# A change to a kernel

A Trainium2 kernel in Tile. Each change is traced through the code before it is run; then its result is given, and at the end why.

## The reference

~~~python
import jax, jax.numpy as jnp
from jax import lax
import numpy as np
D_MODEL = 2048
BATCH = 1
SEQ = 1024
DEPTH = 1
D_MIX = D_MODEL
D_A = D_MIX // 2
CHUNK = 128
A_GROUPS = 8
A_GROUP_W = D_A // A_GROUPS
D_B = D_MIX - D_A
HEAD_DIM = 64
N_Q_HEADS = D_B // HEAD_DIM
N_KV_HEADS = 4
Q_PER_KV = N_Q_HEADS // N_KV_HEADS
D_KV = N_KV_HEADS * HEAD_DIM
WINDOW = 128
BLOCK = WINDOW
ROPE_THETA = 10000.0
NORM_EPS = 1e-5
SPLIT_SIZES = (D_A, D_A, D_A, D_B, D_KV, D_KV, D_B)
D_IN = sum(SPLIT_SIZES)
kernel_name = "hymba_gmlp_swa_sink_adaln"
def rms_norm(x, g):
    xf = x.astype(jnp.float32)
    y = xf * lax.rsqrt(jnp.mean(xf * xf, axis=-1, keepdims=True) + NORM_EPS)
    return (y * g.astype(jnp.float32)).astype(x.dtype)
def layer_norm(x, g, b):
    xf = x.astype(jnp.float32)
    mu = jnp.mean(xf, axis=-1, keepdims=True)
    xc = xf - mu
    var = jnp.mean(xc * xc, axis=-1, keepdims=True)
    y = xc * lax.rsqrt(var + NORM_EPS)
    return (y * g.astype(jnp.float32) + b.astype(jnp.float32)).astype(x.dtype)
def modulate(h, shift, scale):
    return h * (1.0 + scale[:, None, :]) + shift[:, None, :]
def rope_tables(seq, dtype):
    inv_freq = ROPE_THETA ** (-jnp.arange(0, HEAD_DIM, 2, dtype=jnp.float32) / HEAD_DIM)
    ang = jnp.arange(seq, dtype=jnp.float32)[:, None] * inv_freq[None, :]
    return jnp.cos(ang).astype(dtype), jnp.sin(ang).astype(dtype)
def apply_rope(x, cos, sin):
    x1, x2 = jnp.split(x, 2, axis=-1)
    c = cos[None, :, None, :]
    s = sin[None, :, None, :]
    return jnp.concatenate([x1 * c - x2 * s, x2 * c + x1 * s], axis=-1)
def chunked_spatial_gating(u, v, ln_g, ln_b, w_s, b_s):
    bsz, seq, _ = v.shape
    n_chunks = seq // CHUNK
    v = layer_norm(v, ln_g, ln_b)
    vg = v.reshape(bsz, n_chunks, CHUNK, A_GROUPS, A_GROUP_W)
    w = w_s * jnp.tril(jnp.ones((CHUNK, CHUNK), w_s.dtype))[None]
    s = jnp.einsum('gts,bcsgd->bctgd', w, vg) + b_s.T[None, None, :, :, None]
    return u * s.reshape(bsz, seq, D_A)
def sliding_window_sink_attention(q, k, v, sinks):
    bsz, seq = q.shape[0], q.shape[1]
    nb = seq // BLOCK
    qb = q.reshape(bsz, nb, BLOCK, N_KV_HEADS, Q_PER_KV, HEAD_DIM)
    kb = k.reshape(bsz, nb, BLOCK, N_KV_HEADS, HEAD_DIM)
    vb = v.reshape(bsz, nb, BLOCK, N_KV_HEADS, HEAD_DIM)
    pad = ((0, 0), (1, 0), (0, 0), (0, 0), (0, 0))
    k_band = jnp.concatenate([jnp.pad(kb, pad)[:, :-1], kb], axis=2)
    v_band = jnp.concatenate([jnp.pad(vb, pad)[:, :-1], vb], axis=2)
    scale = HEAD_DIM ** -0.5
    scores = jnp.einsum('bnqkgd,bnjkd->bnkgqj', qb, k_band).astype(jnp.float32) * scale
    blk = jnp.arange(nb)[:, None]
    qpos = blk * BLOCK + jnp.arange(BLOCK)[None, :]
    kpos = (blk - 1) * BLOCK + jnp.arange(2 * BLOCK)[None, :]
    rel = qpos[:, :, None] - kpos[:, None, :]
    valid = (rel >= 0) & (rel < WINDOW) & (kpos[:, None, :] >= 0)
    scores = jnp.where(valid[None, :, None, None, :, :], scores, -jnp.inf)
    sink = sinks.astype(jnp.float32).reshape(N_KV_HEADS, Q_PER_KV)[None, None, :, :, None, None]
    m = jnp.maximum(jnp.max(scores, axis=-1, keepdims=True), sink)
    p = jnp.exp(scores - m)
    denom = jnp.sum(p, axis=-1, keepdims=True) + jnp.exp(sink - m)
    probs = (p / denom).astype(v.dtype)
    out = jnp.einsum('bnkgqj,bnjkd->bnqkgd', probs, v_band)
    return out.reshape(bsz, seq, N_Q_HEADS * HEAD_DIM)
def setup_inputs(seed: int = 0) -> dict:
    key = jax.random.key(seed)
    ks = jax.random.split(key, 16)
    f32 = jnp.float32
    ada_std = 0.2 * D_MODEL ** -0.5
    return {
        "x": jax.random.normal(ks[0], (BATCH, SEQ, D_MODEL), f32),
        "c": jax.random.normal(ks[1], (BATCH, D_MODEL), f32),
        "w_ada": jax.random.normal(ks[2], (DEPTH, D_MODEL, 3 * D_MODEL), f32) * ada_std,
        "b_ada": jax.random.normal(ks[3], (DEPTH, 3 * D_MODEL), f32) * 0.02,
        "norm_g": 1.0 + 0.02 * jax.random.normal(ks[4], (DEPTH, D_MODEL), f32),
        "w_in": jax.random.normal(ks[5], (DEPTH, D_MODEL, D_IN), f32) * D_MODEL ** -0.5,
        "ln_v_g": 1.0 + 0.02 * jax.random.normal(ks[6], (DEPTH, D_A), f32),
        "ln_v_b": 0.02 * jax.random.normal(ks[7], (DEPTH, D_A), f32),
        "w_spatial": jax.random.normal(ks[8], (DEPTH, A_GROUPS, CHUNK, CHUNK), f32) * (0.5 * CHUNK ** -0.5),
        "b_spatial": 1.0 + 0.02 * jax.random.normal(ks[9], (DEPTH, A_GROUPS, CHUNK), f32),
        "sinks": 0.5 * jax.random.normal(ks[10], (DEPTH, N_Q_HEADS), f32),
        "w_out": jax.random.normal(ks[11], (DEPTH, D_MIX, D_MODEL), f32) * D_MIX ** -0.5,
        "w_ada_final": jax.random.normal(ks[12], (D_MODEL, 2 * D_MODEL), f32) * ada_std,
        "b_ada_final": jax.random.normal(ks[13], (2 * D_MODEL,), f32) * 0.02,
        "final_norm_g": 1.0 + 0.02 * jax.random.normal(ks[14], (D_MODEL,), f32),
    }
def reference(x, c, w_ada, b_ada, norm_g, w_in, ln_v_g, ln_v_b, w_spatial, b_spatial,
              sinks, w_out, w_ada_final, b_ada_final, final_norm_g):
    bsz, seq, _ = x.shape
    c_act = jax.nn.silu(c)
    cos, sin = rope_tables(seq, x.dtype)
    offs = np.cumsum((0,) + SPLIT_SIZES)[:-1].tolist()[1:]
    for l in range(DEPTH):
        mod = c_act @ w_ada[l] + b_ada[l]
        shift, scale, gate = jnp.split(mod, 3, axis=-1)
        h = modulate(rms_norm(x, norm_g[l]), shift, scale)
        proj = h @ w_in[l]
        u_a, v_a, z_a, q, k, v, z_b = jnp.split(proj, offs, axis=-1)
        y_a = chunked_spatial_gating(u_a, v_a, ln_v_g[l], ln_v_b[l], w_spatial[l], b_spatial[l])
        q = apply_rope(q.reshape(bsz, seq, N_Q_HEADS, HEAD_DIM), cos, sin)
        k = apply_rope(k.reshape(bsz, seq, N_KV_HEADS, HEAD_DIM), cos, sin)
        v = v.reshape(bsz, seq, N_KV_HEADS, HEAD_DIM)
        y_b = sliding_window_sink_attention(q, k, v, sinks[l])
        y = jnp.concatenate([y_a * jax.nn.silu(z_a), y_b * jax.nn.silu(z_b)], axis=-1)
        x = x + gate[:, None, :] * (y @ w_out[l])
    mod_f = c_act @ w_ada_final + b_ada_final
    shift_f, scale_f = jnp.split(mod_f, 2, axis=-1)
    return modulate(rms_norm(x, final_norm_g), shift_f, scale_f)
_first_inputs = setup_inputs
def setup_inputs(seed=0):
    import zlib
    import numpy as np
    out = dict(_first_inputs(seed))
    spreads = {}
    factors = {'b_ada': 5.787,
     'norm_g': 8.0,
     'ln_v_g': 32.299,
     'ln_v_b': 33.233,
     'w_spatial': 2.975,
     'b_spatial': 32.889,
     'sinks': 64.0,
     'final_norm_g': 7.786,
     'b_ada_final': 2.701}
    for name, (base, spread) in spreads.items():
        noise = np.random.default_rng([zlib.crc32(name.encode()), seed]).standard_normal(out[name].shape)
        drawn = base * np.exp(spread * noise) if base else spread * noise
        out[name] = __import__('jax').numpy.asarray(drawn.astype(out[name].dtype))
    for name, factor in factors.items():
        out[name] = (out[name] * factor).astype(out[name].dtype)
    return out
_narrow_inputs = setup_inputs
def setup_inputs(seed=0):
    out = dict(_narrow_inputs(seed))
    wider = {'ln_v_g': 4.56, 'ln_v_b': 4.56, 'b_spatial': 4.57, 'sinks': 12.0, 'final_norm_g': 3.12}
    for name, times in wider.items():
        mean = out[name].mean()
        out[name] = (mean + times * (out[name] - mean)).astype(out[name].dtype)
    return out
_drawn_inputs = setup_inputs
def setup_inputs(seed=0):
    import zlib
    import numpy as np
    out = dict(_drawn_inputs(seed))
    spreads = {}
    factors = {}
    for name, (base, spread) in spreads.items():
        noise = np.random.default_rng([zlib.crc32(name.encode()), seed]).standard_normal(out[name].shape)
        drawn = base * np.exp(spread * noise) if base else spread * noise
        out[name] = __import__('jax').numpy.asarray(drawn.astype(out[name].dtype))
    for name, factor in factors.items():
        out[name] = (out[name] * factor).astype(out[name].dtype)
    return out
~~~

## The kernel

This version passes the check below. Parts that the changes do not touch are left out, as marked.

~~~python
from collections import deque
from contextlib import ExitStack, nullcontext
import numpy as np
import concourse.bass as bass
import concourse.tile as tile
from concourse import mybir
from concourse._compat import with_exitstack
F32 = mybir.dt.float32
F32R = mybir.dt.float32r
AF = mybir.ActivationFunctionType
ALU = mybir.AluOpType
P = 128
D = 2048
S = 1024
HALF = 512
KT = D // P
# ... lines 17 to 24 left out
def R(t):
    return t.bitcast(F32R)
@with_exitstack
def hybrid_layer(ctx: ExitStack, tc: tile.TileContext, A, out):
    nc = tc.nc
    sp, act, dve, pool, pe = nc.sync, nc.scalar, nc.vector, nc.gpsimd, nc.tensor
    sb = ctx.enter_context(tc.tile_pool(name="sb", bufs=1))
    psum = ctx.enter_context(tc.tile_pool(name="psum", bufs=1, space=bass.MemoryType.PSUM))
# ... lines 33 to 36 left out
    def sm(w, tag, bufs=4, p=P):
        i = turn.get(tag, 0)
        turn[tag] = i + 1
        key = (tag, i % bufs)
        if key not in smalls:
            smalls[key] = st([p, w], f"{tag}_s{i}")
        return smalls[key]
    banks8 = {t: [psum.tile([P, 512], F32, tag=f"{t}{i}", name=f"{t}{i}") for i in range(4)] for t in ("mm", "att")}
    def four(tag):
        return banks8[tag]
    sc_bank, pt_bank, pv_bank = banks8["att"][:2], banks8["att"][2], banks8["att"][3]
    cols = st([P, NCOL], "cols")
    cb = st([P, D], "cb")
    ident = st([P, P], "ident")
    mask = [st([P, 256], f"mask{i}") for i in range(2)]
    ones = st([P, P], "ones")
    tril = st([P, P], "tril")
    snk = st([P, 16], "snk")
    nsnk = st([P, 16], "nsnk")
    mhalf = st([P, 4], "mhalf")
    scale_c = st([P, KT], "scale_c")
# ... lines 58 to 66 left out
    w_hi = [st([P, 512], f"wh{i}") for i in range(3)]
    w_lo = [st([P, 512], f"wl{i}") for i in range(3)]
# ... lines 69 to 72 left out
    Y = [st([P, 2, 512], f"y{j}") for j in range(8)]
    F = [st([P, 512], f"t{i}") for i in range(NF)]
# ... lines 75 to 77 left out
    def al():
        return free.popleft()
    def fr(*ts):
        free.extend(ts)
    def alr():
        return free_r.popleft()
    def frr(*ts):
        free_r.extend(ts)
    rows_d = dram.tile([5, KT, P], F32, name="rows_d")
    raws = list(w_raw)
    nw = [0, 0]
    lo_pool = [False]
    ahead = [False]
    def boost():
        return tc.high_priority() if ahead[0] else nullcontext()
    def chunk(src):
        r = raws[nw[0] % len(raws)]
        nw[0] += 1
        with boost():
            sp.dma_start(out=r, in_=src)
        return r
    def split_w(r, kk, keep=None):
        i = nw[1] % 3
        nw[1] += 1
        with boost():
            if keep is not None:
                act.activation(R(keep[:, :256]), r[:, kk, 256:], AF.Copy)
                dve.tensor_tensor(R(keep[:, 256:512]), r[:, kk, 256:], keep[:, :256], op=ALU.subtract)
                act.activation(R(w_hi[i][:, :256]), r[:, kk, :256], AF.Copy)
                dve.tensor_tensor(R(w_lo[i][:, :256]), r[:, kk, :256], w_hi[i][:, :256], op=ALU.subtract)
                return R(w_hi[i]), R(w_lo[i])
            act.activation(R(w_hi[i]), r[:, kk, :], AF.Copy)
            (pool if lo_pool[0] else dve).tensor_tensor(R(w_lo[i]), r[:, kk, :], w_hi[i], op=ALU.subtract)
        return R(w_hi[i]), R(w_lo[i])
    nr = [0]
    rings = list(ring)
    def next_ring():
        i = nr[0]
        nr[0] += 1
        return rings[i % len(rings)]
    def mod_col(kind, kt, dst):
        acc = C_B + 16 * ADA[kind] + kt
        prev = cols[:, acc:acc + 1]
        for hf in range(2):
            t = next_ring()
            sp.dma_start(out=t, in_=A["ada"][ADA[kind], kt][:, hf * 1024:hf * 1024 + 1024])
            o = sm(1, "pc") if hf == 0 else dst
            dve.tensor_tensor_reduce(t, t, cb[:, hf * 1024:hf * 1024 + 1024], scale=1.0, scalar=prev,
                                     op0=ALU.mult, op1=ALU.add, accum_out=o)
            prev = o
            yield
    def x_stat(t):
        for hf in range(2):
            r = next_ring()
            sp.dma_start(out=r, in_=A["xn"][4 + t][:, hf * 1024:hf * 1024 + 1024])
            act.activation(r, r, AF.Square, accum_out=ssx[:, 2 * t + hf:2 * t + hf + 1])
            yield
    def rstd_cols(dst, ss, n):
        dve.tensor_scalar(ss, ss, 1.0 / n, EPS, op0=ALU.mult, op1=ALU.add)
        pool.tensor_tensor(dst, ss, mhalf[:, :dst.shape[1]], op=ALU.pow)
    def spread(cols_, b, dst, dg):
        for t in range(4):
            dve.tensor_scalar(dg[:, t * P:t * P + P], ident, cols_[:, t:t + 1], None, op0=ALU.mult)
        for t in range(4):
            pe.matmul(b[:, t * P:t * P + P], lhsT=ones, rhs=dg[:, t * P:t * P + P], start=True, stop=True)
        act.activation(dst, b, AF.Copy)
    def to_row(i, c):
        pe.transpose(pv_bank[:KT, :P], c, ident)
        t = sm(P, "row", bufs=1, p=KT)
        act.activation(t, pv_bank[:KT, :P], AF.Copy)
        sp.dma_start(out=rows_d[i], in_=t)
    def load_row(i, pc, t):
        src = rows_d[i].rearrange("k p -> (k p)")[pc * 512:pc * 512 + 512]
        sp.dma_start(out=t, in_=src.partition_broadcast(P))
# ... lines 152 to 157 left out
    def feature_major(ps, c, W, kt):
        w = slice(c * P, c * P + P)
        mm3(ps, W[0][:, w], W[1][:, w], R(Hh[kt]), R(Hl[kt]), kt == 0, kt == KT - 1)
    def token_major(ps, t, W, kt, w, opens=True, closes=True):
        tk = slice(t * P, t * P + P)
        mm3(ps, R(Hh[kt])[:, tk], R(Hl[kt])[:, tk], W[0][:, w], W[1][:, w], opens and kt == 0, closes and kt == KT - 1)
    def kt_step(g, banks, W, kt):
        if g == "kv":
            for c in range(2):
                feature_major(banks[c], c, W, kt)
            for t in range(4):
                token_major(banks[2 + t // 2][:, (t % 2) * 256:(t % 2) * 256 + 256], t, W, kt, slice(256, 512),
                            t % 2 == 0, t % 2 == 1)
        elif g in ("va0", "va1"):
            for t in range(4):
                token_major(banks[t], t, W, kt, slice(0, 512))
        else:
# ... lines 175 to 180 stand in the diff
        credit[0] += credit[1]
        while credit[0] >= 1 and side:
            credit[0] -= 1
            try:
                next(side[0])
                settle()
            except StopIteration:
                side.pop(0)
    def drain():
        while side:
            credit[0] = 1
            tick()
    def background(n):
        while n > 0 and bg:
            try:
                next(bg[0])
                n -= 1
            except StopIteration:
                bg.popleft()
    def project(gs, tags, per_kt=None, bgn=None, after_kt=None, look=(0, 0)):
        banks = {g: four(t) for g, t in zip(gs, tags)}
        steps = [(kt, g) for kt in range(KT) for g in gs]
        raw, W = {}, {}
        def fetch(i):
            if i < len(steps):
                kt, g = steps[i]
                if (g, kt // 2) not in raw:
                    raw[g, kt // 2] = chunk(A["win"][GI[g], kt // 2])
        def split(i):
            if i < len(steps) and i not in W:
                fetch(i)
                kt, g = steps[i]
                W[i] = split_w(raw[g, kt // 2], kt % 2)
        for i, (kt, g) in enumerate(steps):
            if g == gs[0] and per_kt is not None:
                per_kt(kt)
            for k in range(i, i + look[0] + 1):
                fetch(k)
            for k in range(i, i + look[1] + 1):
                split(k)
            kt_step(g, banks[g], W.pop(i), kt)
            if g == gs[-1]:
                if after_kt is not None:
                    after_kt(kt)
                tick()
                if bgn and kt % 2:
                    background(bgn[kt // 2 % len(bgn)])
        return banks
    def grab(dst, ps):
        with tc.high_priority():
            act.activation(dst, ps, AF.Copy)
    def rope(X1, X2, ta, tb, cos, sin):
        dve.tensor_tensor(ta, X1, cos, op=ALU.mult)
        pool.tensor_tensor(tb, X2, sin, op=ALU.mult)
        dve.tensor_tensor(ta, ta, tb, op=ALU.subtract)
        dve.tensor_tensor(tb, X1, sin, op=ALU.mult)
        pool.tensor_tensor(X2, X2, cos, op=ALU.mult)
        dve.tensor_tensor(X2, X2, tb, op=ALU.add)
        act.activation(R(X1), ta, AF.Copy)
        dve.tensor_tensor(R(ta), ta, X1, op=ALU.subtract)
        act.activation(R(tb), X2, AF.Copy)
        dve.tensor_tensor(R(X2), X2, tb, op=ALU.subtract)
        return X1, tb, ta, X2
    def k_stack(parts, j):
        h1, h2, l1, l2 = parts
        rs = slice(32 * j, 32 * j + 32)
        for k, (a, b) in ((K1[j], (h1, h2)), (K2[j], (l1, l2))):
            for r, s in enumerate((a, b, a, b)):
                sp.dma_start(out=k[32 * r:32 * r + 32, P:], in_=s[rs])
    def q_stack(parts, pair):
        Q = [alr() for _ in range(2)]
        for i in range(2):
            hh = 2 * pair + i
            for r, s in enumerate(parts):
                sp.dma_start(out=Q[i][32 * r:32 * r + 32], in_=s[32 * hh:32 * hh + 32])
        return Q
    def v_stage(ps):
        for t in range(4):
            src = ps[t // 2][:, (t % 2) * 256:(t % 2) * 256 + 256].rearrange("p (k d) -> p k d", k=4)
            v = V[1 + t]
            act.activation(R(v[:, :, 0:64]), src, AF.Copy)
            dve.tensor_tensor(R(v[:, :, 64:128]), src, v[:, :, 0:64], op=ALU.subtract)
    def scores(h, kv, pair, n, Q):
        i0 = turn.get("sc", 0)
        turn["sc"] = i0 + 1
        h0 = 4 * kv + 2 * pair
        sps, p = sc_bank[i0 % 2], pring[i0 % len(pring)]
        mk = mask[1 if (h == 0 and n == 0) else 0]
        nm, d2, e2, r2 = sm(2, "nm"), sm(2, "d2"), sm(2, "e2"), sm(2, "r2")
        ps = [p[:, 256 * i:256 * i + 256] for i in range(2)]
        for i in range(2):
            o = sps[:, 256 * i:256 * i + 256]
# ... lines 273 to 290 stand in the diff
            for i in range(2):
# ... lines 292 to 299 stand in the diff
        for j in range(2):
            v = R(V[n + j])[:, kv, :]
            pe.matmul(pv[:, :256], lhsT=v, rhs=R(ph)[:, 256 * j:256 * j + 256], start=j == 0, stop=False)
            pe.matmul(pv[:, :256], lhsT=v, rhs=R(pl)[:, 256 * j:256 * j + 256], start=False, stop=j == 1)
# ... lines 304 to 313 stand in the diff
        return tt[2 * (i % 2)], tt[2 * (i % 2) + 1]
    Qs, parts = {}, {}
    def rope_q(kv):
        parts[kv] = rope(*x_pair(kv), *tpair(kv), *cs)
    def stack(kv, pair):
        Qs[kv, pair] = q_stack(parts[kv], pair)
    done = [0]
    def attention(h):
        units = [(kv, pair, n) for kv in range(4) for pair in range(2) for n in range(4)]
        p, pt = {}, {}
        for s_ in range(len(units) + 3):
            if 0 <= s_ - 2 < len(units):
                pt[s_ - 2] = probs_t(p.pop(s_ - 2))
# ... lines 327 to 329 left out
            if s_ < len(units):
                kv, pair, n = units[s_]
                p[s_] = scores(h, kv, pair, n, Qs[kv, pair])
                if n == 3:
                    frr(*Qs.pop((kv, pair)))
                    if kv < 3:
                        stack(kv + 1, pair)
                if pair == 0 and n == 2 and kv < 3:
                    rope_q(kv + 1)
            yield
    def prep_spatial():
        wsp, rg = ring[:2]
        sp.dma_start(out=wsp.rearrange("p (g t) -> p g t", g=8), in_=A["wsT"])
        sp.dma_start(out=rg, in_=A["bs"].rearrange("g t -> (g t)").partition_broadcast(P))
        dve.tensor_tensor(wsp.rearrange("p (g t) -> p g t", g=8), wsp.rearrange("p (g t) -> p g t", g=8),
                          tril.unsqueeze(1).broadcast_to((P, 8, P)), op=ALU.mult)
        for q in range(2):
            b = sc_bank[q]
            for i in range(4):
                pe.matmul(b[:, i * P:i * P + P], lhsT=ones, rhs=wsp[:, (4 * q + i) * P:(4 * q + i + 1) * P], start=True, stop=True)
            for i in range(4):
                g = 4 * q + i
                ri = rg[:, g * P:g * P + P]
# ... lines 353 to 358 stand in the diff
        for t in range(4):
            va = [Y[t][:, i, :] for i in range(2)]
# ... lines 361 to 372 stand in the diff
    S_ = cs + pring + tt[:3]
    def spatial(wsp, rg):
        for g in range(8):
            b = banks8["att"][g % 4]
            for t in range(4):
                pe.matmul(b[:, t * P:t * P + P], lhsT=Y[t][:, g // 4, (g % 4) * P:(g % 4) * P + P],
                          rhs=wsp[:, g * P:g * P + P], start=True, stop=True)
            dve.scalar_tensor_tensor(S_[g].rearrange("p (a b) -> p a b", a=4), b.rearrange("p (a b) -> p a b", a=4),
                                     cols[:, C_LG + g:C_LG + g + 1],
                                     rg[:, g * P:g * P + P].unsqueeze(1).broadcast_to((P, 4, P)),
                                     op0=ALU.mult, op1=ALU.add)
            if g % 2:
                yield
    waiting = []
    def z_mul(base):
        for c in range(4):
            y = Y[base + c // 2][:, c % 2, :]
            pool.tensor_tensor(y, y, zz[c], op=ALU.mult)
    def settle():
        while waiting and done[0] >= waiting[0][1]:
            z_mul(waiting.pop(0)[0])
    def silu_gate(ps, base, need=0):
        for c in range(4):
            with tc.high_priority():
                act.activation(zz[c], ps[c], AF.Silu)
        waiting.append((base, need))
        settle()
    def u_gate(ps, base, s):
        for c in range(4):
            grab(Y[base + c // 2][:, c % 2, :], ps[c])
        for c in range(4):
            y = Y[base + c // 2][:, c % 2, :]
            dve.tensor_tensor(y, y, s[c], op=ALU.mult)
    def build_h(kt, x, rb):
        sh = shift_c[:, kt:kt + 1]
        dve.scalar_tensor_tensor(x, x, scale_c[:, kt:kt + 1], rb, op0=ALU.mult, op1=ALU.mult)
        act.activation(R(Hh[kt]), x, AF.Identity, bias=sh)
        dve.scalar_tensor_tensor(R(Hl[kt]), x, sh, Hh[kt], op0=ALU.add, op1=ALU.subtract)
    ORDER = [4, 5, 6, 7, 0, 1, 2, 3]
    def split_y(js):
        for j in js:
            for i in range(2):
                a, b = alr(), alr()
                act.activation(R(a), Y[j][:, i, :], AF.Copy)
                dve.tensor_tensor(R(b), Y[j][:, i, :], a, op=ALU.subtract)
                Hh[2 * j + i], Hl[2 * j + i] = a, b
    def out_evac(ps, t, c0, w, grow, ssq, k, am):
        s = al()
        x = Y[2 * t + c0 // 1024][:, (c0 // 512) % 2, c0 % 512:c0 % 512 + w]
        dve.tensor_tensor(s[:, :w], ps, grow, op=ALU.mult)
        dve.tensor_tensor(x, x, s[:, :w], op=ALU.add)
        act.activation(s[:, :w], x, AF.Square, accum_out=ssq[:, k:k + 1])
        if am is not None:
            dve.tensor_tensor(x, x, am, op=ALU.mult)
        fr(s)
    def y_mm(ps, f, t, Wh, Wl, first, last):
        tk = slice(t * P, t * P + P)
        mm3(ps, R(Hh[f])[:, tk], R(Hl[f])[:, tk], Wh, Wl, first, last)
    def out_phase(h, bgn):
        G = [load_row(0, c, al()) for c in range(4)]
        Am = [load_row(1, c, al()) for c in range(4)] if h else [None] * 4
        Bm = [load_row(2, c, al()) for c in range(4)] if h else [None] * 4
        for j in ORDER:
            t, hf = 4 * h + j // 2, j % 2
            sp.dma_start(out=Y[j], in_=A["xn"][t][:, hf * 1024:hf * 1024 + 1024])
        ssq = sm(20, "ssq", bufs=2)
        for c in range(4):
            if c == 3 and h:
                break
            bk = four("att" if c % 2 == 0 else "mm")
            for pr in range(8):
                raw = chunk(A["wout"][c, pr])
                for kk in range(2):
                    W = split_w(raw, kk)
                    f = 2 * ORDER[pr] + kk
                    for t in range(4):
                        y_mm(bk[t], f, t, W[0], W[1], pr == 0 and kk == 0, pr == 7 and kk == 1)
                    if c == 3:
                        frr(Hh[f], Hl[f])
                background(bgn[pr % len(bgn)])
            for t in range(4):
                out_evac(bk[t], t, 512 * c, 512, G[c], ssq, 5 * t + c, Am[c])
        if h == 0:
            fr(*G)
            for t in range(4):
                dve.memset(ssq[:, 5 * t + 4:5 * t + 5], 0.0)
            return ssq
        hold = [alr() for _ in range(8)] + [k[:, :512] for k in K1 + K2]
        bk = four("mm")
        for pr in range(8):
            raw = chunk(A["wout"][3, pr])
            for kk in range(2):
                W = split_w(raw, kk, hold[2 * pr + kk])
                f = 2 * ORDER[pr] + kk
                for t in range(4):
                    y_mm(bk[t][:, :256], f, t, W[0][:, :256], W[1][:, :256], pr == 0 and kk == 0, pr == 7 and kk == 1)
        for t in range(4):
            out_evac(bk[t][:, :256], t, 1536, 256, G[3][:, :256], ssq, 5 * t + 3, Am[3][:, :256])
        bk = four("att")
        for t in range(4):
            for i in range(KT):
                W = R(hold[i])
                y_mm(bk[t][:, :256], 2 * ORDER[i // 2] + i % 2, t, W[:, :256], W[:, 256:512], i == 0, i == KT - 1)
            out_evac(bk[t][:, :256], t, 1792, 256, G[3][:, 256:], ssq, 5 * t + 4, Am[3][:, 256:])
            finish(h, t, ssq, Bm)
    def finish(h, t, ssq, Bm):
        v, r = sm(1, "fv"), sm(1, "frs")
        dve.reduce_sum(v, ssq[:, 5 * t:5 * t + 5], axis=mybir.AxisListType.X)
        rstd_cols(r, v, D)
        for hf in range(2):
            for i in range(2):
                x = Y[2 * t + hf][:, i, :]
                dve.scalar_tensor_tensor(x, x, r, Bm[2 * hf + i], op0=ALU.mult, op1=ALU.add)
            sp.dma_start(out=out[4 * h + t][:, hf * 1024:hf * 1024 + 1024], in_=Y[2 * t + hf].rearrange("p a b -> p (a b)"))
    for q in range(2):
        w = slice(1024 * q, 1024 * q + 1024)
        sp.dma_start(out=cb[:, w], in_=A["c"][w].partition_broadcast(P))
        act.activation(cb[:, w], cb[:, w], AF.Silu)
    pool.memset(ones, 1.0)
    dve.memset(mhalf, -0.5)
    sp.dma_start(out=cols, in_=A["cols"])
    dve.tensor_scalar(cols[:, C_B:C_B + 16], cols[:, C_B:C_B + 16], 1.0, None, op0=ALU.add)
    dve.tensor_scalar(cols[:, C_B + 48:C_B + 64], cols[:, C_B + 48:C_B + 64], 1.0, None, op0=ALU.add)
    X = [F[i // 2] if i % 2 == 0 else Y[4 + i // 4][:, (i // 2) % 2, :] for i in range(KT)]
    acc, rb, sq = F[8], F[9], F[10:12]
    rings = ring + [y.rearrange("p a b -> p (a b)") for y in Y[1:4]]
    raws = w_raw + Y[:1]
    def g1_kt(kt):
        if kt == 2:
            sp.dma_start(out=ident, in_=A["ident"])
        for _ in mod_col("scale", kt, scale_c[:, kt:kt + 1]):
            pass
        sp.dma_start(out=X[kt], in_=A["xT"][0, kt])
        Hh[kt], Hl[kt] = alr(), alr()
        a = scale_c[:, kt:kt + 1]
        dve.tensor_tensor(a, a, cols[:, C_G + kt:C_G + kt + 1], op=ALU.mult)
        act.activation(R(Hh[kt]), X[kt], AF.Copy, scale=a)
        dve.scalar_tensor_tensor(R(Hl[kt]), X[kt], a, Hh[kt], op0=ALU.mult, op1=ALU.subtract)
        if kt == 0:
            act.activation(acc, X[kt], AF.Square)
        else:
            q = sq[kt % 2]
            act.activation(q, X[kt], AF.Square)
            pool.tensor_tensor(acc, acc, q, op=ALU.add)
    vb = project(["va0", "va1"], ["mm", "att"], per_kt=g1_kt)
    rings = list(ring)
    raws = list(w_raw)
    nr[0] = nw[0] = 0
    def g1_evac(i, t):
        grab(Y[t][:, i, :], vb[("va0", "va1")[i]][t])
    g1_evac(0, 0)
    with tc.high_priority():
        b = banks8["mm"][0]
        for t in range(4):
            pe.matmul(b[:, t:t + 1], lhsT=acc[:, t * P:t * P + P], rhs=ones[:, :1], start=True, stop=True)
        v4 = sm(4, "v4")
        dve.tensor_scalar(v4, b[:, :4], 1.0 / D, EPS, op0=ALU.mult, op1=ALU.add)
        pool.tensor_tensor(rx[0], v4, mhalf, op=ALU.pow)
        spread(rx[0], b, rb, sq[0])
    for i in range(2):
        for t in range(4):
            if i + t:
                g1_evac(i, t)
    def g2_kt(kt):
        for _ in mod_col("shift", kt, shift_c[:, kt:kt + 1]):
            pass
        build_h(kt, X[kt], rb)
    kq = project(["kv", "q0"], ["att", "mm"], per_kt=g2_kt)
    sp.dma_start(out=tril, in_=A["tril"])
    for i in range(2):
        sp.dma_start(out=mask[i], in_=A["mask"][i])
    sp.dma_start(out=snk, in_=A["sinks"].partition_broadcast(P))
    dve.tensor_scalar(nsnk, snk, -1.0, None, op0=ALU.mult)
    for j in range(4):
        pool.memset(K1[j][:, :P], 0.0)
        pool.memset(K2[j][:, :P], 0.0)
    pool.memset(V[0], 0.0)
    def gate_bg():
        for kt in range(KT):
            yield from mod_col("gate", kt, gate_c[:, kt:kt + 1])
        to_row(0, gate_c)
        for t in range(4):
            yield from x_stat(t)
    def corr_bg():
        to_row(3, shift_c)
        for pc in range(4):
            load_row(3, pc, misc)
            for c2 in range(4):
                t = next_ring()
                sp.dma_start(out=t, in_=A["wvaT"][pc, c2])
                for i in range(2):
                    c = 2 * c2 + i
                    acc_ = corr[:, c:c + 1] if pc % 2 else corr2[:, c:c + 1]
                    prev = 0.0 if pc == 0 else (corr2 if pc % 2 else corr)[:, c:c + 1]
                    ti = t[:, 512 * i:512 * i + 512]
                    dve.tensor_tensor_reduce(ti, ti, misc, scale=1.0, scalar=prev,
                                             op0=ALU.mult, op1=ALU.add, accum_out=acc_)
                yield
        to_row(4, corr)
    def final_bg():
        for kt in range(KT):
            yield from mod_col("scale_f", kt, scf_c[:, kt:kt + 1])
        dve.tensor_tensor(scf_c, scf_c, cols[:, C_FG:C_FG + 16], op=ALU.mult)
        for kt in range(KT):
            yield from mod_col("shift_f", kt, shf_c[:, kt:kt + 1])
# ... lines 578 to 580 left out
    def half(h, kq):
        ahead[0] = True
        done[0], credit[0], credit[1] = 0, 0.0, 0.0
        for i, n in enumerate(("cos", "sin")):
            sp.dma_start(out=cs[i], in_=A[n][h])
        for i in range(2):
            grab(zz[2 + i], kq["kv"][i])
        def q_grab(ps, kvs):
            for i in range(4):
                grab(x_pair(kvs[i // 2])[i % 2], ps[i])
        q_grab(kq["q0"], (0, 1))
        kparts = rope(zz[2], zz[3], zz[0], zz[1], *cs)
        k_stack(kparts, 0)
        rope_q(0)
        stack(0, 0)
        v_stage(kq["kv"][2:])
        stack(0, 1)
        for j in range(1, 4):
            k_stack(kparts, j)
        lo_pool[0] = h == 0
        side.append(attention(h))
# ... lines 602 to 636 stand in the diff
        split_y((2, 3))
        if h == 0:
            background(1000)
            bg.append(final_bg())
        ssq = out_phase(h, (2,))
        if h == 0:
            background(1000)
            to_row(1, scf_c)
            to_row(2, shf_c)
        return ssq
    ssq = half(0, kq)
    for t in [cb[:, 512 * i:512 * i + 512] for i in range(4)]:
        fr(t)
    v4 = sm(4, "v4")
    sx = ssx.rearrange("p (t two) -> p t two", two=2)
    dve.tensor_tensor(v4, sx[:, :, 0], sx[:, :, 1], op=ALU.add)
    rstd_cols(rx[1], v4, D)
    rb, dg = al(), al()
    with tc.high_priority():
        spread(rx[1], pt_bank, rb, dg)
    fr(dg)
    for kt in range(KT):
        x = al()
        sp.dma_start(out=x, in_=A["xT"][1, kt])
        Hh[kt], Hl[kt] = alr(), alr()
        build_h(kt, x, rb)
        fr(x)
    fr(rb)
    Am = [load_row(1, c, al()) for c in range(4)]
    Bm = [load_row(2, c, al()) for c in range(4)]
    for t in range(4):
        for c in range(4):
            x = Y[2 * t + c // 2][:, c % 2, :]
            dve.tensor_tensor(x, x, Am[c], op=ALU.mult)
        finish(0, t, ssq, Bm)
    fr(*Am, *Bm)
    for j in range(4):
        act.activation(R(K1[j][:, :P]), K1[j][:, 512:], AF.Copy)
        act.activation(R(K2[j][:, :P]), K2[j][:, 512:], AF.Copy)
    V[0], V[4] = V[4], V[0]
    kq = project(["kv"], ["att"])
    kq.update(project(["q0"], ["mm"]))
    half(1, kq)
def kernel(x, c, w_ada, b_ada, norm_g, w_in, ln_v_g, ln_v_b, w_spatial, b_spatial,
# ... lines 681 to 685 left out
    x = np.asarray(x).reshape(S, D)
# ... lines 687 to 692 left out
    parts = [w_ada[:, D:2 * D], w_ada[:, :D], w_ada[:, 2 * D:], w_fin[:, D:], w_fin[:, :D]]
    biases = [b_ada[D:2 * D], b_ada[:D], b_ada[2 * D:], b_fin[D:], b_fin[:D]]
    ada = np.stack([p.T.reshape(KT, P, D) for p in parts])
    cols = np.concatenate([col(np.asarray(norm_g)[0])] + [col(b) for b in biases]
                          + [col(final_norm_g), col(np.asarray(ln_v_g)[0]), col(np.asarray(ln_v_b)[0])], axis=1)
    u, va, za = w_in[:, :1024], w_in[:, 1024:2048], w_in[:, 2048:3072]
    q, k, v, zb = w_in[:, 3072:4096], w_in[:, 4096:4352], w_in[:, 4352:4608], w_in[:, 4608:]
    qp = q.reshape(D, 4, 4, 2, 32).transpose(0, 1, 3, 2, 4).reshape(D, 1024)
# ... lines 701 to 732 left out
    A = {n: nc.dram_tensor(n, a.shape, mybir.dt.from_np(a.dtype), kind="ExternalInput").ap() for n, a in arrays.items()}
# ... lines 734 to 738 left out
~~~

## The check

Each version is built for the chip and then run in the instruction-level simulator with its race detector on. The run must end, and the outputs must be finite and agree with the reference within bounds. A version can fail by a data race, a semaphore race, a deadlock, NaN or inf, wrong values, a read of memory that it has not written, or a refusal by the build. The simulator fills memory that was never written with NaN and refuses most reads of bytes that still belong to an earlier tile. Tile gives a tile its slot at its first write; tiles of one tag take their slots in the order in which the code first writes them, while other ready work may be reordered; a deadlock over slots is found when the kernel is built. The race detector takes semaphore waits and drains, with what follows from them, as order. Queue order serves between TensorE's matmuls and transposes, except in the row-tile case below; on another engine it does not order a compute instruction's write after an earlier compute instruction's read, whatever the distance. It also counts as data races, when nothing orders them, two engines on one PSUM bank and 32-partition quadrant, reads included; two matmuls from different row tiles of one tiling mode into one bank and quadrant; and two Pool instructions in which different Q7 cores both read or both write the same 16 partitions, the cores being counted from each operand's start partition. A wait on an engine's compute instruction covers its earlier compute instructions. Most reads of SBUF or PSUM bytes last written under another tensor's name are refused, padding included.

## Change 1, to the kernel above

~~~diff
--- before.py
+++ after.py
@@ -175,6 +175,8 @@
             for c in range(4):
                 feature_major(banks[c], c, W, kt)
     bg = deque()
+    def soon():
+        return tc.high_priority(600)
     side = []
     credit = [0.0, 0.0]
     def tick():
@@ -273,18 +275,19 @@
             q = R(Q[i])[:, n * P:n * P + P]
             pe.matmul(o, lhsT=q, rhs=R(K1[kv])[:, n * P:n * P + 256], start=True, stop=False)
             pe.matmul(o, lhsT=q, rhs=R(K2[kv])[:, n * P:n * P + 256], start=False, stop=True)
-        for i in range(2):
-            o = sps[:, 256 * i:256 * i + 256]
-            dve.tensor_tensor_reduce(ps[i], o, mk, scale=-0.125, scalar=nsnk[:, h0 + i:h0 + i + 1],
-                                     op0=ALU.add, op1=ALU.min, accum_out=nm[:, i:i + 1])
-        dve.tensor_tensor(e2, snk[:, h0:h0 + 2], nm, op=ALU.add)
-        for i in range(2):
-            act.activation(ps[i], ps[i], AF.Exp, bias=nm[:, i:i + 1], scale=-1.0, accum_out=d2[:, i:i + 1])
-        act.activation(e2, e2, AF.Exp)
-        dve.tensor_tensor(d2, d2, e2, op=ALU.add)
-        dve.reciprocal(r2, d2)
-        act.activation(ps[0], ps[0], AF.Copy, scale=r2[:, 0:1])
-        dve.tensor_tensor(ps[1], ps[1], r2[:, 1:2].broadcast_to((P, 256)), op=ALU.mult)
+        with soon():
+            for i in range(2):
+                o = sps[:, 256 * i:256 * i + 256]
+                dve.tensor_tensor_reduce(ps[i], o, mk, scale=-0.125, scalar=nsnk[:, h0 + i:h0 + i + 1],
+                                         op0=ALU.add, op1=ALU.min, accum_out=nm[:, i:i + 1])
+            dve.tensor_tensor(e2, snk[:, h0:h0 + 2], nm, op=ALU.add)
+            for i in range(2):
+                act.activation(ps[i], ps[i], AF.Exp, bias=nm[:, i:i + 1], scale=-1.0, accum_out=d2[:, i:i + 1])
+            act.activation(e2, e2, AF.Exp)
+            dve.tensor_tensor(d2, d2, e2, op=ALU.add)
+            dve.reciprocal(r2, d2)
+            act.activation(ps[0], ps[0], AF.Copy, scale=r2[:, 0:1])
+            dve.tensor_tensor(ps[1], ps[1], r2[:, 1:2].broadcast_to((P, 256)), op=ALU.mult)
         return p
     def probs_t(p):
         for j in range(2):
@@ -292,8 +295,9 @@
                 c = 256 * j + P * i
                 pe.transpose(pt_bank[:, c:c + P], p[:, 256 * i + P * j:256 * i + P * j + P], ident)
         ph, pl = alr(), alr()
-        act.activation(R(ph), pt_bank, AF.Copy)
-        dve.tensor_tensor(R(pl), pt_bank, ph, op=ALU.subtract)
+        with soon():
+            act.activation(R(ph), pt_bank, AF.Copy)
+            dve.tensor_tensor(R(pl), pt_bank, ph, op=ALU.subtract)
         return ph, pl
     def values(kv, pair, n, ph, pl):
         pv = pv_bank
@@ -304,10 +308,11 @@
         frr(ph, pl)
         y = Y[4 + kv][:, pair, n * P:n * P + P]
         tmp = sm(P, "av", bufs=2)
-        act.activation(tmp[:64], pv[64:, :P], AF.Copy)
-        act.activation(tmp[64:], pv[:64, P:256], AF.Copy)
-        dve.tensor_tensor(y[:64], pv[:64, :P], tmp[:64], op=ALU.add)
-        dve.tensor_tensor(y[64:], pv[64:, P:256], tmp[64:], op=ALU.add)
+        with soon():
+            act.activation(tmp[:64], pv[64:, :P], AF.Copy)
+            act.activation(tmp[64:], pv[:64, P:256], AF.Copy)
+            dve.tensor_tensor(y[:64], pv[:64, :P], tmp[:64], op=ALU.add)
+            dve.tensor_tensor(y[64:], pv[64:, P:256], tmp[64:], op=ALU.add)
     def x_pair(kv):
         return Y[4 + kv][:, 0, :], Y[4 + kv][:, 1, :]
     def tpair(i):
@@ -353,6 +358,7 @@
                 dve.scalar_tensor_tensor(ri, b[:, i * P:i * P + P], cols[:, C_LB + g:C_LB + g + 1], ri, op0=ALU.mult, op1=ALU.add)
         return wsp, rg
     def norm_v(h):
+        assert not waiting
         if h == 0:
             for i in range(2):
                 load_row(4, i, zz[i])
@@ -361,12 +367,14 @@
             if h == 0:
                 for i in range(2):
                     dve.scalar_tensor_tensor(va[i], va[i], rx[0][:, t:t + 1], zz[i], op0=ALU.mult, op1=ALU.add)
+                yield
             stt, mv, rs = sm(12, "bst"), sm(2, "mv"), sm(1, "rs")
             for i in range(2):
                 dve.bn_stats(stt[:, 6 * i:6 * i + 6], va[i])
             dve.bn_aggr(mv, stt.rearrange("p (a b) -> p a b", a=2))
             dve.tensor_scalar(mv[:, 1:2], mv[:, 1:2], EPS, None, op0=ALU.add)
             pool.tensor_tensor(rs, mv[:, 1:2], mhalf[:, :1], op=ALU.pow)
+            yield
             for i in range(2):
                 dve.tensor_scalar(va[i], va[i], mv[:, 0:1], rs, op0=ALU.subtract, op1=ALU.mult)
             yield
@@ -602,35 +610,35 @@
         def start(kt):
             if kt == 9:
                 credit[0], credit[1] = 0.0, (0.8 if h == 0 else 0.58)
-        q1 = project(["q1"], ["mm"], bgn=(1,), after_kt=start)["q1"]
+        q1 = project(["q1"], ["mm"], bgn=(2,), after_kt=start)["q1"]
         q_grab(q1, (2, 3))
         if h:
             for i, g in enumerate(("va0", "va1")):
                 ps = project([g], ["mm"])[g]
                 for t in range(4):
                     grab(Y[t][:, i, :], ps[t])
-        silu_gate(project(["zb0"], ["mm"], bgn=(1,))["zb0"], 4, 16)
+        silu_gate(project(["zb0"], ["mm"], bgn=(0,))["zb0"], 4, 16)
         ln = norm_v(h)
         def ln_step(kt):
-            if kt >= 6 and kt % 2 == 0:
+            if kt >= 4:
                 next(ln, None)
-        zb1 = project(["zb1"], ["mm"], bgn=(1,), after_kt=ln_step)["zb1"]
+        zb1 = project(["zb1"], ["mm"], bgn=(0,), after_kt=ln_step)["zb1"]
         for _ in ln:
             pass
         silu_gate(zb1, 6, 32)
         rings[:] = ring[2:]
         wr = prep_spatial()
         side.append(spatial(*wr))
-        ps = project(["u0"], ["mm"], bgn=(1,))["u0"]
+        ps = project(["u0"], ["mm"], bgn=(0,))["u0"]
         drain()
         rings[:] = ring
         lo_pool[0] = False
         u_gate(ps, 0, S_[:4])
-        u_gate(project(["u1"], ["mm"], bgn=(1,))["u1"], 2, S_[4:])
-        silu_gate(project(["za0"], ["mm"], bgn=(1,))["za0"], 0)
+        u_gate(project(["u1"], ["mm"], bgn=(2,))["u1"], 2, S_[4:])
+        silu_gate(project(["za0"], ["mm"], bgn=(2,))["za0"], 0)
         def release(kt):
             frr(Hh[kt], Hl[kt])
-        ps = project(["za1"], ["mm"], bgn=(1,), after_kt=release)["za1"]
+        ps = project(["za1"], ["mm"], bgn=(2,), after_kt=release)["za1"]
         split_y((4, 5, 6, 7))
         split_y((0, 1))
         silu_gate(ps, 2)
~~~

### Trace

1. Hunks in order.
 - `soon()` is new: a context manager, `tc.high_priority(600)`.
 - `scores`: the vector and scalar chain over `sc_bank`, `ps`, `nm`, `d2`, `e2`, `r2` moves under `soon()`. The operands are the same.
 - `probs_t`: the two evacuations of `pt_bank` into `ph` and `pl` move under `soon()`.
 - `values`: the four `pv_bank` readers move under `soon()`.
 - `norm_v`: `assert not waiting` is added, and there are two more yields per `t` (one of them only for h = 0).
 - `half`: `bgn` for q1 goes 1 to 2; for zb0, zb1 and u0, 1 to 0; for u1, za0 and za1, 1 to 2. `ln_step` now fires at every kt from 4. These steer `rows_d`, `corr`, `misc`, the `ring` tiles and `zz`.

2. Does the priority change alter a dependence in `scores`? The write of `ps[i]` and `nm` by `tensor_tensor_reduce`, the `Exp` that reads them, the add into `d2`, the reciprocal, and the two scalings are traced in the same order with the same operands. Tile derives its edges from that trace, so priority only picks among ready instructions. `soon()` encloses no `alr()`, `frr()` or first tile write that moved in trace order: `ph, pl = alr(), alr()` stays before the block, and `tmp` is obtained before its block. No bank changes owner. The wrapped regions keep their waits.

3. Is the order between `probs_t` and `values` disturbed on `pt_bank` or `pv_bank`? `pe.transpose` into `pt_bank` remains traced before the two readers, and the next unit's transposes follow them in the trace, so write after read is tracked. Likewise for `pv_bank`, including `to_row`, which uses `pv_bank[:KT, :P]`. `to_row` is synchronous Python and cannot be interleaved inside `values`. That closes on the tracked accesses, not on engine queue order.

4. Can `assert not waiting` fire? `norm_v` is a generator, so it runs at the first `next(ln)`, which is in zb1 at kt = 4. For h = 0, `start(9)` sets the rate 0.8 before that kt's `tick()`. Ticks: kt 9 to 15 of q1 give 7, zb0 gives 16, total 23, and 23 × 0.8 = 18.4, so 18 attention steps. The loop `range(len(units) + 3)` with probs at `s_ - 2` implies values at `s_ - 3`, though lines 327 to 329 are left out. After 18 steps `done` would be 15, so `(4, 16)` stays waiting. The first tick of zb1 brings 19.2, the 19th step, `done` = 16, and `settle()` runs `z_mul(4)`. By `ln_step(4)` four ticks have passed (21.6). `waiting` is empty.

5. The same for h = 1: 7 + 16 + 16 + 16 = 55 ticks at 0.58 give 31.9, so 31 steps and `done` = 28, past 16 when zb0's gate is appended. It is multiplied immediately. The assert holds in both halves.

6. With `norm_v` starting at kt = 4, what does it read for h = 0? `load_row(4, i, zz[i])` reads `rows_d[4]`. The only printed writer is `to_row(4, corr)`, the last statement of `corr_bg`, after the loops `for pc in range(4)` and `for c2 in range(4)`. The `yield` sits inside the c2 loop, so there are 4 × 4 = 16 yields, and `to_row(4, corr)` runs only on the 17th `next`.

7. Before the change: q1 gives `background(1)` at kt = 1, 3, ..., 15, 8 steps. zb0 gives 8 more, total 16. In zb1, kt = 1 makes the 17th `next`, which runs `to_row(4, corr)`, raises StopIteration and moves to the next generator. The first `ln_step` fired at kt = 6, after that. So the passing code had the row written in time. It also shows that `corr_bg` heads the queue or was finished earlier: behind `gate_bg`, with 32 + 8 yields, it could not have been done by then.

8. After the change: q1 gives `background(2)` eight times. The first call yields (pc 0, c2 0) and (0, 1). The fourth, at kt = 7, yields (1, 2) and (1, 3). The eighth, at kt = 15, yields (3, 2) and (3, 3). Inside `background`, `n -= 1` reaches 0 on the 16th yield and `while n > 0 and bg` stops. The generator is suspended just after its last `yield`, and `to_row(4, corr)` has not run.

9. Does anything resume it before `norm_v`? zb0 has `bgn=(0,)`: the tuple is truthy, but `background(0)` fails `n > 0` at once. zb1 does the same at kt 1 and 3. `tick()` advances only `side`, not `bg`. So at zb1 kt = 4, `load_row(4, 0, zz[0])` is traced with no earlier write of `rows_d[4]`. The next non-zero background is in u1, long after.

10. Could Tile put the later `to_row(4)` first? No: dependencies follow trace order, so the late DMA is a write after this read. Row 3 was written by `to_row(3, shift_c)` on the first `corr_bg` step. Row 4's bytes are still unwritten DRAM, which the simulator holds as NaN. `zz` is what `scalar_tensor_tensor` adds into `Y[t]`, which `bn_stats` then reads. The origin is a read of never-written memory.

11. Lines 578 to 580 are left out and presumably queue the generators. An extra step of `corr_bg` taken there would supply the 17th `next`; nothing printed shows one.

12. Remaining places. `norm_v` has 12 yields at h = 0 against 12 `ln_step` calls (kt 4 to 15), then `for _ in ln` exhausts it before `silu_gate(zb1, 6, 32)` rewrites `zz`. `stt, mv, rs` are obtained and used within one `t`, so the four-deep `sm` rotation holds. `gate_bg` work left over is finished before `out_phase` loads row 0. `rings[:] = ring[2:]` still precedes `prep_spatial`, and with u0 at 0 no background touches the rings there.

13. Weighing: priorities and the assert close by steps 2 to 5. The fault is the missing seventeenth step: on every schedule row 4 is read before it is written, unless the unseen lines prime the generator. The forecast is a read of unwritten DRAM through `load_row(4, ...)`, with NaN as its consequence.

Verdict before the run: it reads memory that it has not written, or goes out of bounds (chance of passing: 14 in 100).

### Result

The version produced NaN or inf.

~~~text
NonfiniteError: rows_d_178 has 65536 nan elements, 100%
~~~

## Trying a fix

Step 8 found it: `to_row(4, corr)` misses its seventeenth resume. Hence `rows_d_178`: 65536 is 128 partitions by the 512 values of one `load_row`. The zb0 count of 0 is the fault; three steps there restore the nineteen calls before `norm_v`, even behind unseen lines, without changing zb1.

~~~diff
--- before.py
+++ after.py
@@ -618,5 +618,5 @@
                 for t in range(4):
                     grab(Y[t][:, i, :], ps[t])
-        silu_gate(project(["zb0"], ["mm"], bgn=(0,))["zb0"], 4, 16)
+        silu_gate(project(["zb0"], ["mm"], bgn=(1, 0, 0))["zb0"], 4, 16)
         ln = norm_v(h)
         def ln_step(kt):
~~~

`bgn=(1, 0, 0)` steps at kt 1, 7 and 13. The first resumes `corr_bg` past its last yield, so row 4 is written before `norm_v` reads it. Remaining `gate_bg` work uses `ring` before `prep_spatial` claims its tiles and is finished before `out_phase`. No tile is added. The remaining risk is a race or later fault that the NaN hid, perhaps from the new priorities; that seems smaller than the chance of a clean run. Chance of passing: 88 in 100.

The patched version passed the check.

The run confirms that steps in zb0 end the NaN; it ran no chip. The patch cures the fault, giving up three of zb0's eight zeros. That the zb0 count is the fault is too narrow: zb1's zeros share it, since on the printed code one step at its kt 1 or 3 would also have come before `norm_v` starts at kt 4. On the printed code the step at kt 1 suffices; those at 7 and 13 guard against left-out lines, a guess. "Remaining `gate_bg` work uses `ring` before `prep_spatial`" is false of its later steps: `background(2)` in u1, za0 and za1 comes after. That `gate_bg` is queued next is also a guess.

## Why change 1 failed

The rule comes from the code: a generator's last statement runs only on the `next` after its final `yield`. Before the change, the single steps in zb0 and in zb1 up to kt = 5 left room for that call ahead of the first `ln_step`.

A chip would be harmed (not run): by the code the load takes whatever bytes DRAM holds, and they are added into the first half's `Y[0]` to `Y[3]`.

The trace in hindsight. The forecast was right about the cause. The check reports the fault as NaN in the row tensor, which step 10 gave as the content of the unwritten row.

Steps 8 and 9 decided it. The recounts agree: 16 yields; 23 × 0.8 = 18.4; 55 × 0.58 = 31.9; 12 yields against 12 `ln_step` calls.

Step 4 rested on left-out lines 327 to 329 for when `done` rises, and step 11 on 578 to 580 for how the generators are queued. The failing result settles the second doubt: no unseen extra step wrote the row in time. The patched version passed with the priorities, the assert and the extra yields of `norm_v` in place, which agrees with what steps 2 to 5 and 12 expected of them.

To carry over. When a change moves background generator steps between phases, count the `next` calls up to the first reader. Work placed after the last `yield` needs one call more than the number of yields.
